# A change to a kernel

A Trainium2 kernel in raw Bass. Each change is traced through the code before it is run; then its result is given, and at the end why.

## The inputs

From the reference program:

~~~python
D_MODEL = 1024
BATCH = 1
SEQ = 1024
DEPTH = 1
CHUNK = 64
HEAD_DIM = 64
EPS = 1e-6
NEG_INF = -1e30
GDN_HEADS = D_MODEL // (2 * HEAD_DIM)
GDN_WIDTH = GDN_HEADS * HEAD_DIM
GDN_CONV = 4
SWA_Q_HEADS = D_MODEL // (2 * HEAD_DIM)
SWA_KV_HEADS = SWA_Q_HEADS // 4
SWA_WIDTH = SWA_Q_HEADS * HEAD_DIM
SWA_KV_WIDTH = SWA_KV_HEADS * HEAD_DIM
SWA_WINDOW = 128
SWA_WIN_CHUNKS = -(-SWA_WINDOW // CHUNK)
REL_BUCKETS = 32
REL_MAX_DIST = 128
MIX_WIDTH = GDN_WIDTH + SWA_WIDTH
IN_SIZES = (GDN_WIDTH, GDN_WIDTH, GDN_WIDTH, GDN_WIDTH, GDN_HEADS, GDN_HEADS, SWA_WIDTH, SWA_KV_WIDTH, SWA_KV_WIDTH)
IN_WIDTH = 4 * GDN_WIDTH + 2 * GDN_HEADS + SWA_WIDTH + 2 * SWA_KV_WIDTH
PEER_HEADS = 8
PEER_NKEYS = 128
PEER_EXPERTS = PEER_NKEYS * PEER_NKEYS
PEER_TOPK = 16
PEER_KEY_HALF = 128
PEER_BLOCK = 128
PLE_DIM = 256
kernel_name = 'hybrid_gdn_swa_peer_block'
_drawn_inputs = setup_inputs
def setup_inputs(seed: int = 0) -> dict:
    key = jax.random.key(seed)
    ks = jax.random.split(key, 21)
    f32 = jnp.float32
    L = DEPTH
    def nrm(k, shape, scale):
        return jax.random.normal(k, shape, f32) * scale
    def gain(k, shape):
        return 1.0 + 0.05 * jax.random.normal(k, shape, f32)
    return {
        'x': nrm(ks[0], (BATCH, SEQ, D_MODEL), 1.0),
        'p': nrm(ks[1], (DEPTH, BATCH, SEQ, PLE_DIM), 1.0),
        'g_mix': gain(ks[2], (L, D_MODEL)),
        'w_in': nrm(ks[3], (L, D_MODEL, IN_WIDTH), D_MODEL ** -0.5),
        'gdn_conv_w': nrm(ks[4], (L, GDN_CONV, 3 * GDN_WIDTH), GDN_CONV ** -0.5),
        'gdn_a_log': jnp.log(jax.random.uniform(ks[5], (L, GDN_HEADS), f32, 1.0, 16.0)),
        'gdn_dt_bias': jnp.log(jnp.expm1(jax.random.uniform(ks[6], (L, GDN_HEADS), f32, 1e-3, 0.1))),
        'gdn_norm_g': gain(ks[7], (L, HEAD_DIM)),
        'swa_q_norm_g': gain(ks[8], (L, HEAD_DIM)),
        'swa_k_norm_g': gain(ks[9], (L, HEAD_DIM)),
        'swa_sinks': nrm(ks[10], (L, SWA_Q_HEADS), 0.5),
        'rel_bias': nrm(ks[11], (REL_BUCKETS, SWA_Q_HEADS), 0.1),
        'w_out': nrm(ks[12], (L, MIX_WIDTH, D_MODEL), MIX_WIDTH ** -0.5),
        'g_ffn': gain(ks[13], (L, D_MODEL)),
        'peer_w_query': nrm(ks[14], (L, D_MODEL, PEER_HEADS * 2 * PEER_KEY_HALF), D_MODEL ** -0.5),
        'peer_sub_keys': nrm(ks[15], (L, 2, PEER_HEADS, PEER_NKEYS, PEER_KEY_HALF), PEER_KEY_HALF ** -0.5),
        'peer_u': nrm(ks[16], (L, PEER_EXPERTS, D_MODEL), D_MODEL ** -0.5),
        'peer_v': nrm(ks[17], (L, PEER_EXPERTS, D_MODEL), 0.3),
        'g_ple': gain(ks[18], (L, D_MODEL)),
        'ple_w_gate': nrm(ks[19], (L, D_MODEL, D_MODEL), D_MODEL ** -0.5),
        'ple_w_proj': nrm(ks[20], (L, PLE_DIM, D_MODEL), PLE_DIM ** -0.5),
    }
def setup_inputs(seed=0):
    import zlib
    import numpy as np
    out = dict(_drawn_inputs(seed))
    spreads = {}
    factors = {'swa_q_norm_g': 5.724,
     'swa_k_norm_g': 5.395,
     'swa_sinks': 8.0,
     'rel_bias': 3.615,
     'g_ple': 6.711}
    for name, (base, spread) in spreads.items():
        noise = np.random.default_rng([zlib.crc32(name.encode()), seed]).standard_normal(out[name].shape)
        drawn = base * np.exp(spread * noise) if base else spread * noise
        out[name] = __import__('jax').numpy.asarray(drawn.astype(out[name].dtype))
    for name, factor in factors.items():
        out[name] = (out[name] * factor).astype(out[name].dtype)
    return out
~~~

## The kernel

This version passes the check below. Parts that the changes do not touch are left out, as marked.

~~~python
from contextlib import ExitStack
import numpy as np
import concourse.bass as bass
from concourse import mybir
ALU = mybir.AluOpType
ACT = mybir.ActivationFunctionType
AX = mybir.AxisListType
F32 = mybir.dt.float32
U32 = mybir.dt.uint32
P = 128
D = 1024
DC = D // P
SEQ = 1024
NT = SEQ // P
# ... lines 15 to 20 left out
TOKW = 2832 - QKV
# ... lines 22 to 28 left out
RELS = 320
PLE = 256
PH = 8
NKEYS = 128
TOPK = 16
NHH = 2 * PH
SLOTS = PH * TOPK
G = 8
NG = SLOTS // G
QCOL = 256
NQ = PH * 2 * 128 // QCOL
# ... lines 40 to 51 stand in the diff
    n = np.abs(rel)
    large = exact + (np.log(np.maximum(n, 1) / exact) / np.log(REL_MAX_DIST / exact) * (half - exact)).astype(np.int32)
    return (rel > 0).astype(np.int32) * half + np.where(n < exact, n, np.minimum(large, half - 1)).astype(np.int32)
def constants():
    c = np.zeros((P, C_ALL), np.float32)
    i = np.arange(P)
    row, col = i[:, None], i[None, :]
# ... lines 59 to 65 left out
    for l in range(LEVELS):
        at = C_LEVEL + l * P
        c[:, at:at + P] = (row >> (l + 1) == col >> (l + 1)) & ((col >> l) & 1 == 1) & ((row >> l) & 1 == 0)
    w = np.arange(WIN)[None, :]
    seen = np.where(row < CHUNK, w < 2 * CHUNK, w >= CHUNK)
# ... lines 71 to 76 stand in the diff
                 swa_sinks, rel_bias, w_out, g_ffn, peer_w_query, peer_sub_keys, peer_u, peer_v, g_ple, ple_w_gate,
# ... lines 78 to 80 left out
    sub_keys, table_u, table_v = peer_sub_keys[0], peer_u[0], peer_v[0]
# ... lines 82 to 86 left out
    with ExitStack() as ctx:
        def signal(name):
            return ctx.enter_context(nc.semaphore(name))
# ... lines 90 to 123 left out
        c_pT_ready = signal("c_pT_ready")
# ... lines 125 to 138 stand in the diff
        v_landed = [signal(f"v_landed{u}") for u in range(G)]
        weights_ready = signal("weights_ready")
        diag_ready = signal("diag_ready")
# ... lines 142 to 145 left out
        vector_front = signal("vector_front")
# ... lines 147 to 197 left out
        scores_ready = signal("scores_ready")
# ... lines 199 to 219 left out
        xb_ready = signal("xb_ready")
        vector_step = signal("vector_step")
        wait_carrier = signal("wait_carrier")
        def sb(where, name, shape, dt=F32):
            return where.enter_context(nc.sbuf_tensor(name, shape, dt))
        bank = [ctx.enter_context(nc.psum_tensor(f"bank{i}", [P, 512], F32)) for i in range(6)]
        acc = ctx.enter_context(nc.psum_tensor("expert_sum", [P, D], F32))
        cst = sb(ctx, "constants", [P, C_ALL])
        ident = cst[:, C_ID:C_ID + P]
# ... lines 229 to 240 left out
        with ExitStack() as a_ctx:
# ... lines 242 to 249 left out
            a_cv = [sb(a_ctx, f"conv_sum{u}", [P, SEQ]) for u in range(2)]
# ... lines 251 to 275 stand in the diff
            vcur = sb(b_ctx, "values_here", [P, P])
        def part(kb, cols):
            return arena[:, int(kb * KB):int(kb * KB) + cols]
# ... lines 279 to 287 left out
        amT = part(37.25, 8 * P).rearrange("p (s n) -> p s n", n=P)
# ... lines 289 to 295 stand in the diff
        nwT, u_sb, v_new, o_inter = knT, part(27.25, GW), part(29.25, GW), part(0, GW)
# ... lines 297 to 302 left out
        h1 = part(11.25, D)
        n2T = part(15.25, D).rearrange("p (c n) -> p c n", n=P)
        h_junk = part(0, D)
        qr = [part(19.25 + u, QCOL) for u in range(2)]
# ... lines 307 to 313 stand in the diff
        ctop = part(7, SLOTS).rearrange("p (h k) -> p h k", k=TOPK)
        cidx = part(7.5, SLOTS).rearrange("p (h k) -> p h k", k=TOPK).bitcast(U32)
        chalf = part(8, SLOTS).rearrange("p (h k) -> p h k", k=TOPK).bitcast(U32)
        chalf_f = part(8.5, 2 * SLOTS).rearrange("p (f s) -> p f s", f=2)
        e_half = part(9.5, 2 * SLOTS).rearrange("p (f s) -> p f s", f=2)
# ... lines 319 to 360 left out
        def _(sp):
# ... lines 362 to 364 left out
            with nc.allow_non_contiguous_dma("vectors of parameters, a few KB, loaded once"):
                sp.dma_start(g_mix_c[:], g_mix[0].rearrange("(c p) -> p c", p=P)).then_inc(g_mix_loaded, 16)
                w_in_v = w_in.rearrange("(c p) n -> p c n", p=P)
                for n in range(3):
                    cols = slice(n * 512, min(n * 512 + 512, TOKW))
# ... lines 370 to 413 left out
            sp.dma_start(bias_t[:], bass.AP(tensor=rel_dram.tensor, offset=WIN - 1 - CHUNK,
                                            ap=[[RELS - 1, P], [P * RELS, NH], [1, WIN]])).then_inc(bias_loaded, 16)
# ... lines 416 to 419 left out
            def experts_store(t):
                sp.wait_ge(h2_ready, (t + 1) * 2)
                sp.dma_start(h2_dram[bass.ds(t * P, P), :], h2_sb[:]).then_inc(h2_stored, 16)
            def front_loads(t):
                at = bass.ds(t * P, P)
                sp.wait_ge(vector_front, t)
                sp.sem_inc(wait_carrier)
                sp.dma_start(qkv_in, conv_dram.rearrange("(c p) n -> p c n", p=P)[:, :, at]).then_inc(qkv_loaded, 16)
                sp.dma_start(tokp, tok_dram[at, :]).then_inc(tok_loaded, 16)
                for i in range(NQ):
# ... lines 430 to 434 left out
                    if i >= 2:
                        sp.wait_ge(query_mm, t * NQ + i - 1)
# ... lines 437 to 444 left out
            sp.wait_ge(vector_front, NT)
            sp.wait_ge(h2_stored, 16 * (NT - 2))
            sp.dma_start(g_ple_b, g_ple.broadcast_to([P, D])).then_inc(c_gain_loaded, 16)
# ... lines 448 to 458 left out
            for u in range(2):
# ... lines 460 to 504 stand in the diff
                return nc.scalar.activation(out_, in_, func, **kw)
# ... lines 506 to 510 left out
            def token_out(t, u, more=True):
                act.wait_ge(a_nT_ready, (t + u + 1) * 2)
                nc.scalar.copy(a_nT[:, :, bass.ds((t + u) * P, P)], a_nTt[u][:]).then_inc(a_nT_copied, 1)
                for n, width in enumerate((512, 512, TOKW - 1024)):
# ... lines 515 to 517 left out
                    nc.scalar.copy(a_tok[u][:, n * 512:n * 512 + width], bank[2 + n][:, 0:width]).then_inc(a_tok_ready, 1)
# ... lines 519 to 530 left out
            def channel_pair(ct):
                for u in range(2):
                    for half in range(2):
                        act.wait_ge(a_channels_mm, (ct + u) * 2 + half + 1)
                        nc.scalar.copy(a_in[u][:, CONV - 1 + half * 512:CONV - 1 + half * 512 + 512],
                                            bank[2 * u + half][:, :]).then_inc(a_in_ready, 1)
# ... lines 537 to 540 left out
            for b in range(4):
                act.wait_ge(keys_T, b + 1)
                half, h0 = b // 2, (b % 2) * 4
                nc.scalar.copy(keysT[:].rearrange("p (h f) n -> p f h n", f=2)[:, half, h0:h0 + 4, :],
                               bank[4 + b % 2][:, :].rearrange("p (h n) -> p h n", n=P)).then_inc(keysT_ready, 1)
            for h in range(NH):
                act.wait_ge(rel_mm, h + 1)
                nc.scalar.copy(rel_rows[:, h, :], bank[4 + h % 2][:, 0:RELS]).then_inc(rel_rows_ready, 1)
# ... lines 549 to 606 left out
            def piece8(t):
# ... lines 608 to 620 left out
                nc.scalar.copy(mixT[:, 0:4, :].rearrange("p s n -> p (s n)"), bank[0][:, :]).then_inc(mix_ready, 1)
# ... lines 622 to 632 left out
            def piece11(t):
                act.wait_ge(av_mm, t + 1)
                nc.scalar.copy(mixT[:, 4:8, :].rearrange("p s n -> p (s n)"), bank[5][:, :]).then_inc(mix_ready, 1)
# ... lines 636 to 639 left out
            def normed_T(t):
                for i in range(2):
                    act.wait_ge(n2_T, 2 * t + i + 1)
                    nc.scalar.copy(n2T[:, 4 * i:4 * i + 4, :].rearrange("p s n -> p (s n)"), bank[2 + i][:, :]).then_inc(n2T_ready, 1)
            def query_pair(t, pair):
                for u in range(2):
                    act.wait_ge(query_mm, NQ * t + 2 * pair + u + 1)
                    nc.scalar.copy(qr[u], bank[4 - u][:, 0:QCOL]).then_inc(qr_ready, 1)
                for u in range(2):
                    act.wait_ge(qr_T, NQ * t + 2 * pair + u + 1)
                    nc.scalar.copy(qrT[u].rearrange("p s n -> p (s n)"),
                                   bank[(5, 2)[u]][:, 0:QCOL]).then_inc(qrT_ready, 1)
                for u in range(2):
                    act.wait_ge(score_mm, NQ * t + 2 * pair + u + 1)
                    at = 2 * (2 * pair + u)
                    nc.scalar.copy(scores[:, at:at + 2, :].rearrange("p s n -> p (s n)"),
                                   bank[u][:, 0:QCOL]).then_inc(scores_ready, 1)
            def piece_gate(t, cols=slice(0, SLOTS)):
                act.wait_ge(gate_arg, 1 if cols.stop == EARLY * G else t + 2)
                f(gate_new[:, cols], gate_new[:, cols], ACT.Exp).then_inc(gate_exp, 1)
            pieces = [lambda t: (piece0(t), piece1(t)), decays_of, lambda t: (piece2(t), piece3(t)),
                      lambda t: (level(t, 1), level(t, 2)), lambda t: (level(t, 3), level(t, 4)), piece6,
                      lambda t: (attention_norm(t), piece8(t)), lambda t: (piece9(t), piece10(t)),
# ... lines 663 to 690 stand in the diff
                else:
# ... lines 692 to 701 left out
            def gate_half(k, n):
                act.wait_ge(h1_mm, 2 * NT + 2 * k + n + 1)
                act.wait_ge(c_gated, k)
# ... lines 705 to 711 stand in the diff
                elif g == NG - 1:
                    pass
# ... lines 714 to 716 left out
                else:
# ... lines 718 to 724 stand in the diff
                gate_half(NT - 1, n)
        @block.tensor
        def _(pe):
            def mm(out_, lhsT, rhs, start=True, stop=True, **kw):
                return nc.tensor.matmul(out_, lhsT, rhs, start=start, stop=stop, **kw)
# ... lines 730 to 739 left out
            def project_tile(t, u):
                first = isinstance(t, int) and t + u == 0
# ... lines 742 to 784 left out
            for h in range(NH):
                if h >= 2:
                    pe.wait_ge(rel_rows_ready, h - 1)
                mm(bank[4 + h % 2][:, 0:RELS], rel_sb[:, h:h + 1].broadcast_to([REL_BUCKETS, P]),
                   cst[0:REL_BUCKETS, C_REL:C_REL + RELS]).then_inc(rel_mm, 1)
# ... lines 790 to 793 left out
            pe.wait_ge(a_in_ready, QKV // P * 2)
            def piece0(t):
                pe.wait_ge(vector_front, t)
                pe.wait_ge(qkv_loaded, (t + 1) * 16)
                for c in range(QKV // P):
                    last = turn(bank[c // 4][:, (c % 4) * P:(c % 4) * P + P], qkv_in[:, c, :])
                    if c % 4 == 3:
                        last.then_inc(qkv_tok, 1)
# ... lines 802 to 944 left out
            def piece12(t):
                fill(2)
                pe.wait_ge(xb_ready, t + 1)
# ... lines 948 to 953 left out
            def query_pair(t, pair):
                n = NQ * t + 2 * pair
                for u in range(2):
                    fill(1)
                    pe.wait_ge(wq_loaded[u], 8 * (QKV // P) + 16 * (NQ // 2) * t + 16 * pair + 16)
                    for c in range(DC):
                        last = mm(bank[4 - u][:, 0:QCOL], n2T[:, c, :], wq[u][:, c, :], c == 0, c == DC - 1)
                    last.then_inc(query_mm, 1)
                for u in range(2):
                    fill(1)
                    pe.wait_ge(qr_ready, n + u + 1)
                    for s in range(2):
                        last = turn(bank[(5, 2)[u]][:, s * P:s * P + P], qr[u][:, s * P:s * P + P])
                    last.then_inc(qr_T, 1)
                for u in range(2):
                    fill(1)
                    pe.wait_ge(qrT_ready, n + u + 1)
                    pe.wait_ge(scores_ready, n - 1 + u if pair else NQ * t)
                    for s in range(2):
                        last = mm(bank[u][:, s * P:s * P + P], qrT[u][:, s, :], keysT[:, 2 * (2 * pair + u) + s, :])
                    last.then_inc(score_mm, 1)
            pieces = [piece0, piece1, lambda t: (piece2(t), piece3(t)), lambda t: (level(t, 1), level(t, 2)),
                      lambda t: (level(t, 3), level(t, 4)), lambda t: (piece6(t), piece7(t, 0), piece7(t, 1)), piece8,
                      lambda t: (piece9(t), piece10(t)), lambda t: (piece11(t), project_out(1)),
                      lambda t: (piece12(t), query_pair(t, 0)), lambda t: query_pair(t, 1), lambda t: query_pair(t, 2),
                      lambda t: query_pair(t, 3), lambda t: None, lambda t: None]
            def add_h1(t):
                pe.wait_ge(h2_ready, t * 2)
# ... lines 982 to 1011 stand in the diff
# ... lines 1012 to 1014 left out
            def turn_rows(k):
                pe.wait_ge(xb_ready, NT + k + 1)
# ... lines 1017 to 1021 left out
            def gate(k, n):
# ... lines 1023 to 1028 left out
            def project_p(k, n):
                pe.wait_ge(c_pT_ready, k + 1)
                for c in range(PLE // P):
                    last = mm(bank[(5, 2)[n]][:, :], c_pT[:, c, :], wp_sb[:, c, n * 512:n * 512 + 512],
                              c == 0, c == PLE // P - 1)
# ... lines 1034 to 1041 stand in the diff
                if g == NG - 1:
                    turn_p(NT - 1)
                elif g % 2:
                    turn_p(k)
                    turn_rows(k)
                    gate(k, 0)
                elif g:
# ... lines 1049 to 1056 stand in the diff
            for n in range(2):
                gate(NT - 1, n)
        @block.vector
        def _(dve):
            v = nc.vector
            counted = [0]
            def steps(t):
                counted[0] += 1
                return counted[0]
# ... lines 1066 to 1071 left out
            with dve.Fori(0, NT // 2) as pair:
                t = pair * 2
                for u in range(2):
                    dve.wait_ge(row_squares, t + u + 1)
                    mean_to_ms(a_rs[:, u:u + 1], a_ss[:, u:u + 1], D).then_inc(mean_square, 1)
# ... lines 1077 to 1079 left out
                    v.tensor_scalar(a_n[u][:], a_x[u][:], a_rs[:, u:u + 1], None, ALU.mult).then_inc(a_n_ready, 1)
                    for i in range(2):
                        dve.wait_ge(a_turned, (t + u) * 2 + i + 1)
                        v.tensor_tensor(a_nTt[u][:, 4 * i:4 * i + 4, :], bank[i][:, :].rearrange("p (c n) -> p c n", n=P),
                                             per_head(g_mix_c[:, 4 * i:4 * i + 4], 4, P), ALU.mult).then_inc(a_nT_ready, 1)
            dve.wait_ge(taps_loaded, 16 * CONV)
            with dve.Fori(0, QKV // P // 2) as pair:
                ct = pair * 2
                for u in range(2):
                    dve.wait_ge(a_in_ready, (ct + u + 1) * 2)
                    for k in range(CONV):
                        tap = conv_c[:, k, bass.ds(ct + u, 1)]
                        if k == 0:
                            ins = v.tensor_scalar(a_cv[u][:], a_in[u][:, k:k + SEQ], tap, None, ALU.mult)
                        else:
                            dve.wait_ge(a_conv_sum, (ct + u) * CONV + k)
                            ins = v.scalar_tensor_tensor(a_cv[u][:], a_in[u][:, k:k + SEQ], tap, a_cv[u][:], ALU.mult, ALU.add)
                        ins.then_inc(a_conv_sum, 1)
# ... lines 1098 to 1306 left out
            def top16(t, values, tops, indices):
                first = slice(0, 8)
# ... lines 1309 to 1314 left out
                dve.sem_inc(wait_carrier)
# ... lines 1316 to 1320 left out
                dve.sem_inc(wait_carrier)
# ... lines 1322 to 1326 left out
                dve.sem_inc(wait_carrier)
# ... lines 1328 to 1332 left out
                dve.sem_inc(wait_carrier)
# ... lines 1334 to 1337 left out
            def best_pair(t, pair):
                dve.wait_ge(scores_ready, NQ * t + 2 * pair + 2)
                dve.sem_inc(wait_carrier)
# ... lines 1341 to 1343 left out
                for i in both:
                    last = v.tensor_tensor(cand[:, i, :].rearrange("p (a b) -> p a b", b=TOPK),
                                           vtop[:, 2 * i, :].unsqueeze(2).broadcast_to([P, TOPK, TOPK]),
                                           vtop[:, 2 * i + 1, :].unsqueeze(1).broadcast_to([P, TOPK, TOPK]), ALU.add)
                last.then_inc(vector_step, 1)
                dve.wait_ge(vector_step, steps(t))
                dve.sem_inc(wait_carrier)
# ... lines 1351 to 1356 stand in the diff
                for half in range(2):
                    if half == 0:
                        ins = v.tensor_scalar(chalf[:, hs, :], cidx[:, hs, :], 4, None, ALU.logical_shift_right)
                    else:
                        ins = v.tensor_scalar(chalf[:, hs, :], cidx[:, hs, :], TOPK - 1, None, ALU.bitwise_and)
                    ins.then_inc(vector_step, 1)
# ... lines 1363 to 1387 stand in the diff
                dve.wait_ge(gate_exp, 1 if h1 == 2 else t + 2)
                v.reduce_sum(g_sum[:, h0:h1], by_head, AX.X).then_inc(vector_step, 1)
                dve.wait_ge(vector_step, steps(t))
                v.reciprocal(g_inv[:, h0:h1], g_sum[:, h0:h1]).then_inc(vector_step, 1)
                dve.wait_ge(vector_step, steps(t))
                v.tensor_tensor(by_head, by_head, per_head(g_inv[:, h0:h1], h1 - h0, TOPK), ALU.mult).then_inc(signal_done, 1)
            pieces = [lambda t: (piece0(t), piece1(t)), decays_of, lambda t: (piece2(t), piece3(t)),
                      lambda t: (level(t, 1), level(t, 2)), lambda t: (level(t, 3), level(t, 4)),
                      lambda t: (level(t, 5), piece7(t, 0), piece7(t, 1)), lambda t: (attention_norm(t), piece8(t)),
# ... lines 1397 to 1451 stand in the diff
                if q == 1:
                    best_pair(0, 2)
# ... lines 1454 to 1467 stand in the diff
                dve.wait_ge(root, 5 * NT + k + 1)
# ... lines 1469 to 1471 left out
                v.scalar_tensor_tensor(c_n, ple_rows(k), c_rs, g_ple_b, ALU.mult, ALU.mult).then_inc(xb_ready, 1)
# ... lines 1473 to 1475 left out
            def result(k):
# ... lines 1477 to 1479 left out
                for n in range(2):
                    half = slice(n * 512, n * 512 + 512)
                    last = v.tensor_tensor(c_o[k % 2][:, half], c_e[:, half], bank[(5, 2)[n]][:, :], ALU.mult)
                last.then_inc(c_gated, 1)
                dve.wait_ge(c_gated, k + 1)
# ... lines 1485 to 1493 stand in the diff
                    normed_rows(0)
                elif g % 2:
                    if k:
                        result(k - 1)
# ... lines 1498 to 1504 stand in the diff
_INS = ["x", "p", "g_mix", "w_in", "gdn_conv_w", "gdn_a_log", "gdn_dt_bias", "gdn_norm_g", "swa_q_norm_g", "swa_k_norm_g",
# ... lines 1506 to 1520 left out
~~~

## The check

Each version is built for the chip and then run in the instruction-level simulator with its race detector on. The run must end, and the outputs must be finite and agree with the reference within bounds. A version can fail by a data race, a semaphore race, a deadlock, NaN or inf, wrong values, a read of memory that it has not written, or a refusal by the build. The simulator fills memory that was never written with NaN and refuses most reads of bytes that still belong to an earlier tile.

## Change 1, to the kernel above

~~~diff
--- before.py
+++ after.py
@@ -40,12 +40,17 @@
 LEAST = -3.0e38
 NP = NT * NG
 EARLY = 2 * TOPK // G
+B = 64
+NB = P // B
+PAIRS = G // NB
+GP = G // 2
 C_ID, C_TRIL, C_BLOCK, C_ONES, C_CH0, C_CH1 = (P * i for i in range(6))
 C_LEVEL = 6 * P
 C_WIN = C_LEVEL + LEVELS * P
 C_IOTA = C_WIN + WIN
 C_REL = C_IOTA + TOPK
-C_ALL = C_REL + RELS
+C_REP = C_REL + RELS
+C_ALL = C_REP + B
 def t5_bucket(rel):
     half = REL_BUCKETS // 2
     exact = half // 2
@@ -71,6 +76,7 @@
     c[:, C_WIN:C_WIN + WIN] = np.where(seen, 0.0, MASKED)
     c[:, C_IOTA:C_IOTA + TOPK] = np.arange(TOPK)
     rel = np.arange(RELS) - (WIN - 1)
+    c[:, C_REP:C_REP + B] = row % B == col[:, :B]
     c[:REL_BUCKETS, C_REL:C_REL + RELS] = t5_bucket(rel)[None, :] == np.arange(REL_BUCKETS)[:, None]
     return c
 def block_kernel(nc, x, p, g_mix, w_in, gdn_conv_w, gdn_a_log, gdn_dt_bias, gdn_norm_g, swa_q_norm_g, swa_k_norm_g,
@@ -125,14 +131,17 @@
         c_proj_mm = signal("c_proj_mm")
         c_gated = signal("c_gated")
         gelu = signal("gelu")
-        ids_taken = signal("ids_taken")
-        first_ids_ready = signal("first_ids_ready")
-        first_ids_taken = signal("first_ids_taken")
-        inputs_ready = signal("inputs_ready")
+        eid_ready = signal("eid_ready")
+        ids_mm = signal("ids_mm")
+        ids_ready = signal("ids_ready")
+        first_gates = signal("first_gates")
+        gates_mm = signal("gates_mm")
+        gates_out = signal("gates_out")
+        rows_mm = signal("rows_mm")
+        rows_ready = signal("rows_ready")
         h2_stored = signal("h2_stored")
         h1_added = signal("h1_added")
         h2_ready = signal("h2_ready")
-        group_ids_ready = signal("group_ids_ready")
         u_used = signal("u_used")
         u_landed = [signal(f"u_landed{u}") for u in range(G)]
         v_used = signal("v_used")
@@ -251,25 +260,24 @@
             a_out = [sb(a_ctx, f"conv_out{u}", [P, SEQ]) for u in range(2)]
         with ExitStack() as b_ctx:
             KB = 256
-            arena = sb(b_ctx, "arena", [P, 49 * KB + 64])
+            arena = sb(b_ctx, "arena", [P, 45 * KB + 64])
             wq = [sb(b_ctx, f"w_query{u}", [P, DC, QCOL]) for u in range(2)]
             u_ring = sb(b_ctx, "u_rows", [P, G, D])
             v_ring = sb(b_ctx, "v_rows", [P, G, D])
             xb_new = sb(b_ctx, "ffn_in_new", [P, D])
-            xb = sb(b_ctx, "ffn_in", [P, D])
-            diag = sb(b_ctx, "weight_diagonals", [P, G, P])
+            xb = sb(b_ctx, "ffn_in", [P, NB, D])
+            diag = sb(b_ctx, "weight_diagonals", [P, 2, G, B])
             h2_sb = xb_new
             w_out_sb = sb(b_ctx, "w_out_sb", [P, DC, D])
             keysT = sb(b_ctx, "keys_by_channel", [P, NHH, P])
             g_ffn_b = sb(b_ctx, "g_ffn_rows", [P, D])
             eid_new = sb(b_ctx, "expert_id_new", [P, SLOTS])
-            eid = sb(b_ctx, "expert_id", [P, SLOTS], U32)
+            eid = sb(b_ctx, "expert_id", [P, 2, SLOTS], U32)
             gate_new = sb(b_ctx, "gate_new", [P, SLOTS])
-            gate = sb(b_ctx, "gate", [P, SLOTS])
-            hid = sb(b_ctx, "hidden", [P, SLOTS])
-            gel = sb(b_ctx, "gelu", [P, SLOTS])
-            act_w = sb(b_ctx, "expert_weight", [P, SLOTS])
-            ids = sb(b_ctx, "group_ids", [P, 4, G], U32)
+            gate = sb(b_ctx, "gate", [P, 2, SLOTS])
+            hid = sb(b_ctx, "hidden", [P, 2, G])
+            gel = sb(b_ctx, "gelu", [P, 2, G])
+            act_w = sb(b_ctx, "expert_weight", [P, 2, G])
             state = sb(b_ctx, "gdn_state", [P, 4, HD])
             kwin = sb(b_ctx, "key_window", [P, WIN])
             vprev = sb(b_ctx, "values_before", [P, P])
@@ -289,7 +297,7 @@
         square = part(37.25, 8 * P)
         qkT = part(41.25, 8 * P).rearrange("p (s n) -> p s n", n=P)
         gdiag = part(41.25, 8 * P).rearrange("p (s n) -> p s n", n=P)
-        mixT = part(45.25, 8 * P).rearrange("p (s n) -> p s n", n=P)
+        mixT = part(37.25, 8 * P).rearrange("p (s n) -> p s n", n=P)
         invT = part(11.25, 8 * P).rearrange("p (s n) -> p s n", n=P)
         step_x = part(15.25, 8 * P).rearrange("p (s n) -> p s n", n=P)
         inv = decT
@@ -307,7 +315,7 @@
         qrT = [part(21.25 + u, QCOL).rearrange("p (s n) -> p s n", n=P) for u in range(2)]
         scores = part(25.25, NHH * P).rearrange("p (s n) -> p s n", n=P)
         cand = part(33.25, PH * 256).rearrange("p (h n) -> p h n", n=256)
-        onehot = part(41.25, 2 * D).rearrange("p (h k a) -> p h k a", h=PH, k=TOPK)
+        onehot = part(41.25, D).rearrange("p (h k a) -> p h k a", h=PH // 2, k=TOPK)
         vtop = part(4, NHH * TOPK).rearrange("p (s k) -> p s k", k=TOPK)
         itop = part(5, NHH * TOPK).rearrange("p (s k) -> p s k", k=TOPK).bitcast(U32)
         itop_f = part(6, NHH * TOPK).rearrange("p (s k) -> p s k", k=TOPK)
@@ -460,45 +468,32 @@
                 sp.wait_ge(rows_stored[u], 16 * NT)
         @block.gpsimd
         def _(pool):
-            def take_ids(t):
-                pool.wait_ge(vector_front, t + 1)
-                pool.sem_inc(wait_carrier)
-                nc.gpsimd.tensor_copy(eid[:], eid_new[:]).then_inc(ids_taken, 1)
-                pool.wait_ge(ids_taken, t + 1)
+            def id_of(q, j):
+                e, g = divmod(q, NG)
+                return eid[:, e % 2, g * G + j:g * G + j + 1]
             def gather_u(q, pair):
                 if q:
                     pool.wait_ge(u_used, (q - 1) * G + 2 * pair + 2)
                     pool.sem_inc(wait_carrier)
                 for j in range(2 * pair, 2 * pair + 2):
                     nc.gpsimd.indirect_dma_start(
-                        u_ring[:, j, :], None, table_u, bass.IndirectOffsetOnAxis(ids[:, q % 4, j:j + 1], 0)).then_inc(u_landed[j], 16)
+                        u_ring[:, j, :], None, table_u, bass.IndirectOffsetOnAxis(id_of(q, j), 0)).then_inc(u_landed[j], 16)
             def gather_v(q, pair):
                 if q:
-                    pool.wait_ge(v_used, (q - 1) * G + 2 * pair + 2)
+                    pool.wait_ge(v_used, (q - 1) * PAIRS + pair + 1)
                     pool.sem_inc(wait_carrier)
                 for j in range(2 * pair, 2 * pair + 2):
                     nc.gpsimd.indirect_dma_start(
-                        v_ring[:, j, :], None, table_v, bass.IndirectOffsetOnAxis(ids[:, q % 4, j:j + 1], 0)).then_inc(v_landed[j], 16)
-            pool.wait_ge(first_ids_ready, 1)
-            nc.gpsimd.tensor_copy(eid[:, 0:EARLY * G], eid_new[:, 0:EARLY * G]).then_inc(first_ids_taken, 1)
-            pool.wait_ge(first_ids_taken, 1)
+                        v_ring[:, j, :], None, table_v, bass.IndirectOffsetOnAxis(id_of(q, j), 0)).then_inc(v_landed[j], 16)
             for q in range(NP):
                 e, g = divmod(q, NG)
-                late = g == 0 and e > 0
-                if late:
-                    for pair in range(G // 2):
-                        gather_v(q - 1, pair)
-                if late or q == EARLY:
-                    take_ids(e)
-                nc.gpsimd.tensor_copy(ids[:, q % 4, :], eid[:, g * G:g * G + G]).then_inc(group_ids_ready, 1)
-                pool.wait_ge(group_ids_ready, q + 1)
-                pool.sem_inc(wait_carrier)
-                for pair in range(G // 2):
-                    if q and not late:
-                        gather_v(q - 1, pair)
+                if q == 0 or q == EARLY or (e and g == 0):
+                    pool.wait_ge(ids_ready, 1 if q == 0 else e + 2)
+                    pool.sem_inc(wait_carrier)
+                for pair in range(PAIRS):
                     gather_u(q, pair)
-            for pair in range(G // 2):
-                gather_v(NP - 1, pair)
+                for pair in range(PAIRS):
+                    gather_v(q, pair)
         @block.scalar
         def _(act):
             def f(out_, in_, func, **kw):
@@ -663,28 +658,47 @@
                       lambda t: (piece11(t), piece12(t)), lambda t: (normed_T(t), query_pair(t, 0)),
                       lambda t: query_pair(t, 1), lambda t: query_pair(t, 2), lambda t: query_pair(t, 3),
                       lambda t: None, piece_gate]
+            def take_ids(t, n, cols):
+                act.wait_ge(ids_mm, n)
+                nc.scalar.copy(eid[:, t % 2, cols], bank[4][:, cols]).then_inc(ids_ready, 1)
+            def take_gates(t, n, cols):
+                act.wait_ge(gates_mm, n)
+                nc.scalar.copy(gate[:, t % 2, cols], bank[4][:, SLOTS + cols.start:SLOTS + cols.stop]).then_inc(gates_out, 1)
+            def take_rows(t):
+                for b in range(NB):
+                    if t:
+                        act.wait_ge(u_used, t * SLOTS - NB + b + 1)
+                    for n in range(2):
+                        act.wait_ge(rows_mm, 2 * NB * t + 2 * b + n + 1)
+                        nc.scalar.copy(xb[:, b, n * 512:n * 512 + 512], bank[2 * b + n][:, :]).then_inc(rows_ready, 1)
             def experts(q):
-                cols = (q % NG) * G
-                act.wait_ge(u_used, q * G + G)
-                f(gel[:, cols:cols + G], hid[:, cols:cols + G], ACT.Gelu).then_inc(gelu, 1)
-                act.wait_ge(weights_ready, q + 1)
-                for j in range(G):
-                    if q:
-                        act.wait_ge(v_used, (q - 1) * G + j + 1)
-                    f(diag[:, j, :], ident, ACT.Copy, scale=act_w[:, cols + j:cols + j + 1]).then_inc(diag_ready, 1)
+                for half in range(2):
+                    cols = slice(half * GP, half * GP + GP)
+                    act.wait_ge(u_used, q * G + cols.stop)
+                    f(gel[:, q % 2, cols], hid[:, q % 2, cols], ACT.Gelu).then_inc(gelu, 1)
+            first, rest, whole = slice(0, EARLY * G), slice(EARLY * G, SLOTS), slice(0, SLOTS)
             for piece in pieces[:9]:
                 piece(0)
             normed_T(0)
-            for pair in range(3):
+            for pair in range(4):
                 query_pair(0, pair)
-            piece_gate(0, slice(0, EARLY * G))
-            query_pair(0, 3)
-            for q in range(1, (NT - 1) * NG):
-                experts(q - 1)
+            take_rows(0)
+            piece_gate(0, first)
+            take_ids(0, 1, first)
+            take_gates(0, 1, first)
+            for q in range((NT - 1) * NG):
+                experts(q)
                 if q == 1:
-                    piece_gate(0, slice(EARLY * G, SLOTS))
+                    piece_gate(0, rest)
+                    take_ids(0, 2, rest)
+                    take_gates(0, 2, rest)
                 for i in front_piece(q):
                     pieces[i](q // NG + 1)
+                if q % NG == NG - 2:
+                    take_ids(q // NG + 1, q // NG + 3, whole)
+                    take_gates(q // NG + 1, q // NG + 3, whole)
+                if q % NG == NG - 1:
+                    take_rows(q // NG + 1)
             def gate_norm(k):
                 if k == NT - 1:
                     act.wait_ge(h2_ready, 2 * NT)
@@ -705,7 +719,7 @@
                 f(c_e[:, n * 512:n * 512 + 512], bank[3 + n][:, :], ACT.Sigmoid).then_inc(c_gate, 1)
             act.wait_ge(vector_front, NT)
             for g in range(NG):
-                experts((NT - 1) * NG + g - 1)
+                experts((NT - 1) * NG + g)
                 k = (g - 1) // 2
                 if g == 0:
                     gate_norm(0)
@@ -718,7 +732,6 @@
                     if k + 1 < NT - 1:
                         gate_norm(k + 1)
                     gate_half(k, 1)
-            experts(NP - 1)
             gate_norm(NT - 1)
             gate_T(NT - 1)
             for n in range(2):
@@ -982,30 +995,65 @@
                 for n in range(2):
                     last = mm(acc[:, n * 512:n * 512 + 512], ident, h1[:, n * 512:n * 512 + 512], True, False)
                 last.then_inc(h1_added, 1)
+            def to_pairs(dst, src, cols):
+                for b in range(NB):
+                    for s in range(NB):
+                        last = mm(bank[4][s * B:s * B + B, dst + cols.start + b:dst + cols.stop:NB], ident[:, b * B:b * B + B],
+                                  src[:, cols.start + s:cols.stop:NB])
+                return last
+            def ids_to_pairs(n, cols):
+                pe.wait_ge(eid_ready, n)
+                to_pairs(0, eid_new, cols).then_inc(ids_mm, 1)
+            def gates_to_pairs(cols):
+                to_pairs(SLOTS, gate_new, cols).then_inc(gates_mm, 1)
+            def rows_to_pairs(t):
+                pe.wait_ge(xb_ready, t + 1)
+                pe.wait_ge(scores_ready, NQ * (t + 1))
+                for b in range(NB):
+                    for n in range(2):
+                        for s in range(NB):
+                            last = mm(bank[2 * b + n][s * B:s * B + B, :], ident[:, b * B:b * B + B],
+                                      xb_new[:, n * 512:n * 512 + 512])
+                        last.then_inc(rows_mm, 1)
             def expert_slots(q):
                 t, g = divmod(q, NG)
                 if g == 0:
                     add_h1(t)
-                for j in range(G):
-                    pe.wait_ge(v_landed[j], (q + 1) * 16)
-                    pe.wait_ge(diag_ready, q * G + j + 1)
+                for pair in range(PAIRS):
+                    for b in range(NB):
+                        pe.wait_ge(v_landed[pair * NB + b], (q + 1) * 16)
+                    pe.wait_ge(diag_ready, 2 * q + (pair * NB) // GP + 1)
                     for n in range(2):
-                        last = mm(acc[:, n * 512:n * 512 + 512], diag[:, j, :], v_ring[:, j, n * 512:n * 512 + 512],
-                                  False, g == NG - 1 and j == G - 1)
+                        for b in range(NB):
+                            last = mm(acc[b * B:b * B + B, n * 512:n * 512 + 512], diag[:, q % 2, pair * NB + b, :],
+                                      v_ring[:, pair * NB + b, n * 512:n * 512 + 512], False,
+                                      g == NG - 1 and pair == PAIRS - 1)
                     last.then_inc(v_used, 1)
-                    yield
-            slots = iter(())
             def fill(n):
-                for _ in range(n):
-                    next(slots, None)
+                pass
             pe.wait_ge(rel_rows_ready, NH)
+            first, rest, whole = slice(0, EARLY * G), slice(EARLY * G, SLOTS), slice(0, SLOTS)
             for piece in pieces:
                 piece(0)
-            for q in range(1, (NT - 1) * NG):
-                slots = expert_slots(q - 1)
+            rows_to_pairs(0)
+            ids_to_pairs(1, first)
+            pe.wait_ge(first_gates, 1)
+            gates_to_pairs(first)
+            for q in range((NT - 1) * NG):
+                t = q // NG + 1
                 for i in front_piece(q):
-                    pieces[i](q // NG + 1)
-                fill(G)
+                    pieces[i](t)
+                if q == 1:
+                    ids_to_pairs(3, rest)
+                    pe.wait_ge(vector_front, 1)
+                    gates_to_pairs(rest)
+                if q % NG == NG - 2:
+                    ids_to_pairs(2 * t + 3, whole)
+                    pe.wait_ge(vector_front, t + 1)
+                    gates_to_pairs(whole)
+                if q % NG == NG - 1:
+                    rows_to_pairs(t)
+                expert_slots(q)
             def turn_p(k):
                 pe.wait_ge(rows_in[k % 2], ple_loaded(k))
                 pe.wait_ge(c_gated, k)
@@ -1034,8 +1082,6 @@
                 last.then_inc(c_proj_mm, 1)
             pe.wait_ge(vector_front, NT)
             for g in range(NG):
-                slots = expert_slots((NT - 1) * NG + g - 1)
-                fill(G)
                 if g == 1:
                     pe.wait_ge(c_w_loaded, 32)
                 k = (g - 1) // 2
@@ -1049,8 +1095,7 @@
                     project_p(k, 0)
                     project_p(k, 1)
                     gate(k, 1)
-            slots = expert_slots(NP - 1)
-            fill(G)
+                expert_slots((NT - 1) * NG + g)
             for n in range(2):
                 project_p(NT - 1, n)
             turn_rows(NT - 1)
@@ -1351,6 +1396,7 @@
                 top16(t, [cand[:, i, :] for i in both], [ctop[:, i, :] for i in both], [cidx[:, i, :] for i in both])
             def pick(t, h0, nh):
                 hs, cols = slice(h0, h0 + nh), slice(h0 * TOPK, (h0 + nh) * TOPK)
+                fill(2)
                 key_numbers = itop_f[:, 2 * h0:2 * (h0 + nh), :]
                 v.tensor_copy(key_numbers, itop[:, 2 * h0:2 * (h0 + nh), :]).then_inc(vector_step, 1)
                 dve.wait_ge(vector_step, steps(t))
@@ -1363,25 +1409,26 @@
                     dve.wait_ge(vector_step, steps(t))
                     v.tensor_copy(chalf_f[:, half, cols], chalf[:, hs, :].rearrange("p h k -> p (h k)")).then_inc(vector_step, 1)
                     dve.wait_ge(vector_step, steps(t))
-                    v.tensor_tensor(onehot[:, hs].rearrange("p h k a -> p (h k) a"),
+                    v.tensor_tensor(onehot[:, 0:nh].rearrange("p h k a -> p (h k) a"),
                                     cst[:, C_IOTA:C_IOTA + TOPK].unsqueeze(1).broadcast_to([P, nh * TOPK, TOPK]),
                                     chalf_f[:, half, cols].unsqueeze(2).broadcast_to([P, nh * TOPK, TOPK]),
                                     ALU.is_equal).then_inc(vector_step, 1)
                     dve.wait_ge(vector_step, steps(t))
                     by_half = key_numbers.rearrange("p (h f) k -> p f h k", f=2)[:, half]
-                    v.tensor_tensor(onehot[:, hs], onehot[:, hs], by_half.unsqueeze(2).broadcast_to([P, nh, TOPK, TOPK]),
+                    v.tensor_tensor(onehot[:, 0:nh], onehot[:, 0:nh], by_half.unsqueeze(2).broadcast_to([P, nh, TOPK, TOPK]),
                                     ALU.mult).then_inc(vector_step, 1)
                     dve.wait_ge(vector_step, steps(t))
-                    v.reduce_sum(e_half[:, half, cols], onehot[:, hs].rearrange("p h k a -> p (h k) a"),
+                    v.reduce_sum(e_half[:, half, cols], onehot[:, 0:nh].rearrange("p h k a -> p (h k) a"),
                                  AX.X).then_inc(vector_step, 1)
                     dve.wait_ge(vector_step, steps(t))
-                dve.wait_ge(ids_taken, t)
+                if t:
+                    dve.wait_ge(ids_mm, t + 1)
                 ins = v.scalar_tensor_tensor(eid_new[:, cols], e_half[:, 0, cols], float(NKEYS), e_half[:, 1, cols],
                                              ALU.mult, ALU.add)
-                ins.then_inc(first_ids_ready if h0 == 0 else vector_step, 1)
-                if h0:
-                    dve.wait_ge(vector_step, steps(t))
+                ins.then_inc(eid_ready, 1)
             def gates(t, h0, h1, signal_done):
+                if t:
+                    dve.wait_ge(gates_mm, t + 1)
                 by_head = gate_new[:, h0 * TOPK:h1 * TOPK].rearrange("p (h k) -> p h k", k=TOPK)
                 v.tensor_tensor(by_head, ctop[:, h0:h1, :], ctop[:, h0:h1, 0:1].broadcast_to([P, h1 - h0, TOPK]),
                                 ALU.subtract).then_inc(gate_arg, 1)
@@ -1397,55 +1444,54 @@
                       lambda t: (piece9(t), piece10(t)), lambda t: (residual(t, 0), residual(t, 1), piece12(t)),
                       lambda t: None, lambda t: best_pair(t, 0), lambda t: best_pair(t, 1), lambda t: best_pair(t, 2),
                       lambda t: (best_pair(t, 3), pick(t, 0, 4)), lambda t: (pick(t, 4, 4), gates(t, 0, PH, vector_front))]
-            def publish(t):
-                dve.wait_ge(vector_front, t + 1)
-                dve.wait_ge(u_used, t * SLOTS)
-                v.tensor_copy(xb[:], xb_new[:]).then_inc(inputs_ready, 1)
-                dve.wait_ge(inputs_ready, t + 1)
-            def publish_gate(t):
-                dve.wait_ge(weights_ready, t * NG)
-                v.tensor_copy(gate[:], gate_new[:]).then_inc(vector_step, 1)
-                dve.wait_ge(vector_step, steps(t))
-            def expert_weights(q):
-                cols = slice((q % NG) * G, (q % NG) * G + G)
-                dve.wait_ge(gelu, q + 1)
-                v.tensor_tensor(act_w[:, cols], gel[:, cols], gate[:, cols], ALU.mult).then_inc(weights_ready, 1)
+            def expert_weights(q, half):
+                e, g = divmod(q, NG)
+                cols = slice(half * GP, half * GP + GP)
+                dve.wait_ge(gelu, 2 * q + half + 1)
+                v.tensor_tensor(act_w[:, q % 2, cols], gel[:, q % 2, cols], gate[:, e % 2, g * G + cols.start:g * G + cols.stop],
+                                ALU.mult).then_inc(weights_ready, 1)
+                dve.wait_ge(weights_ready, 2 * q + half + 1)
+                if q >= 2:
+                    dve.wait_ge(v_used, (q - 2) * PAIRS + (half + 1) * PAIRS // 2)
+                v.tensor_tensor(diag[:, q % 2, cols, :], cst[:, C_REP:C_REP + B].unsqueeze(1).broadcast_to([P, GP, B]),
+                                act_w[:, q % 2, cols].unsqueeze(2).broadcast_to([P, GP, B]), ALU.mult).then_inc(diag_ready, 1)
             def expert_dots(q):
+                e, g = divmod(q, NG)
+                if g == 0:
+                    dve.wait_ge(gates_out, e + 2 if e else 1)
+                if q == EARLY:
+                    dve.wait_ge(gates_out, 2)
                 for j in range(G):
+                    if g == 0 and j < NB:
+                        dve.wait_ge(rows_ready, 2 * NB * e + 2 * j + 2)
                     dve.wait_ge(u_landed[j], (q + 1) * 16)
-                    col = (q % NG) * G + j
-                    v.tensor_tensor_reduce(u_ring[:, j, :], u_ring[:, j, :], xb[:], 1.0, 0.0, ALU.mult, ALU.add,
-                                           hid[:, col:col + 1]).then_inc(u_used, 1)
-                    yield
-            dots = iter(())
+                    v.tensor_tensor_reduce(u_ring[:, j, :], u_ring[:, j, :], xb[:, j % NB, :], 1.0, 0.0, ALU.mult, ALU.add,
+                                           hid[:, q % 2, j:j + 1]).then_inc(u_used, 1)
+            def second_half(q):
+                yield
+                expert_weights(q, 1)
+                yield
+            pending = iter(())
             def fill(n):
                 for _ in range(n):
-                    next(dots, None)
+                    next(pending, None)
             def experts_out(t):
-                dve.wait_ge(v_used, (t + 1) * SLOTS)
+                dve.wait_ge(v_used, (t + 1) * SLOTS // NB)
+                if t < NT - 1:
+                    dve.wait_ge(rows_mm, 2 * NB * (t + 2))
                 for n in range(2):
                     v.tensor_copy(h2_sb[:, n * 512:n * 512 + 512], acc[:, n * 512:n * 512 + 512]).then_inc(h2_ready, 1)
-            def begin(q):
-                fill(2)
-                if q:
-                    expert_weights(q - 1)
-                e, g = divmod(q, NG)
-                if e and g == 0:
-                    publish_gate(e)
-                if e and g == 1:
-                    experts_out(e - 1)
             for piece in pieces[:10]:
                 piece(0)
             best_pair(0, 0)
             pick(0, 0, 2)
-            gates(0, 0, 2, vector_step)
-            dve.wait_ge(vector_step, steps(0))
-            v.tensor_copy(xb[:], xb_new[:])
-            v.tensor_copy(gate[:, 0:EARLY * G], gate_new[:, 0:EARLY * G]).then_inc(vector_step, 1)
-            dve.wait_ge(vector_step, steps(0))
+            gates(0, 0, 2, first_gates)
             for q in range((NT - 1) * NG):
-                dots = expert_dots(q)
-                begin(q)
+                expert_dots(q)
+                expert_weights(q, 0)
+                pending = second_half(q)
+                if q and q % NG == 0:
+                    experts_out(q // NG - 1)
                 if q == 0:
                     best_pair(0, 1)
                     pick(0, 2, 2)
@@ -1454,14 +1500,9 @@
                     best_pair(0, 3)
                     pick(0, 4, 4)
                     gates(0, 2, PH, vector_front)
-                    dve.wait_ge(vector_front, 1)
-                    v.tensor_copy(gate[:, EARLY * G:SLOTS], gate_new[:, EARLY * G:SLOTS]).then_inc(inputs_ready, 1)
-                    dve.wait_ge(inputs_ready, 1)
                 for i in front_piece(q):
                     pieces[i](q // NG + 1)
-                fill(G)
-                if q % NG == NG - 1:
-                    publish(q // NG + 1)
+                fill(2)
             def normed_rows(k):
                 dve.wait_ge(row_squares, 2 * NT + k + 1)
                 mean_to_ms(c_rs, c_ss, D).then_inc(mean_square, 1)
@@ -1485,9 +1526,11 @@
                 v.tensor_tensor(c_o[k % 2], c_o[k % 2], ple_rows(k), ALU.add).then_inc(c_out_ready, 1)
             for g in range(NG):
                 q = (NT - 1) * NG + g
-                dots = expert_dots(q)
-                begin(q)
-                fill(G)
+                expert_dots(q)
+                expert_weights(q, 0)
+                if g == 0:
+                    experts_out(NT - 2)
+                expert_weights(q, 1)
                 k = (g - 1) // 2
                 if g == 0:
                     dve.wait_ge(c_gain_loaded, 16)
@@ -1498,7 +1541,6 @@
                     take_pT(k)
                 elif k + 1 < NT - 1:
                     normed_rows(k + 1)
-            expert_weights(NP - 1)
             experts_out(NT - 1)
             normed_rows(NT - 1)
             result(NT - 1)
~~~

### Trace

1. The hunks in order.
- Constants: B=64, NB=2, PAIRS=4, GP=4, and a C_REP block of 64 columns.
- Semaphores: the ids and inputs signals go. `eid_ready`, `ids_mm`, `ids_ready`, `first_gates`, `gates_mm`, `gates_out`, `rows_mm` and `rows_ready` come.
- SBUF: arena is 4 KiB smaller, `xb` doubled, `diag` [P,2,8,64], `eid` and `gate` doubled, `hid`, `gel` and `act_w` [P,2,8], `ids` gone.
- Arena: `mixT` moves to 37.25, `onehot` is halved.
- Pool: gathers read `eid` directly.
- ACT: `take_ids` and `take_gates` read bank 4, `take_rows` reads banks 0-3, and gelu runs in halves.
- PE: `to_pairs` writes bank 4, `rows_to_pairs` writes banks 0-3, `expert_slots` runs by pairs.
- DVE: `pick`, `gates`, `expert_weights`, `expert_dots`, `experts_out`, and the tail.

2. Space per partition: arena -4096, xb +4096, diag 0, eid +512, gate +512, hid/gel/act_w 3*(64-512) = -1344, ids -128, constants +256. The net is -192 bytes. The arena ends at 45.25 KiB. `onehot` starts at 41.25 and holds 1024 floats, and the largest `nh` is 4, giving 4*16*16 = 1024. It fits.

3. Does the pair layout compute the same sum? `to_pairs` sends token b*64+i, slot 2j+s, to partition s*64+i, column 2j+b. `rows_to_pairs` puts token b*64+i on both halves of `xb[:, b]`, and `expert_dots` uses `j % NB` = b. `diag` is `row % 64 == col` times the weight, so the matmul into `acc[b*B:b*B+B]` sums s = 0 and 1 for token i. The sum is right. Output starts at partitions 0 and 64 are legal column tiles. Each `start=True` clears bits, not data (the Trainium skill, "PSUM — Partial Sum Buffer"), so strided columns written earlier survive. `acc` is seeded by `add_h1`, whose start flag is True, and all later matmuls carry False.

4. Ids counts. `pick` at tile 0 runs three times, so `eid_ready` is 1, 2, 3; tile t then ends at 2t+3. PE waits for 1, 3 and 2t+3. `ids_mm` is 1, 2, then t+2. At q=14 ACT passes n = 0+3 = 3 for tile 1. `pick(1)` waits for `ids_mm` 2. Pool waits for `ids_ready` 1 at q=0, 2 at q=4, 3 at q=16. These agree.
Can ACT overwrite `eid` parity 0 for tile 2 while tile 0's gathers still read it? `ids_mm` 4 follows PE's `v_landed` waits for tile 0, and the PE waits need diag and hence the `u_landed` waits. That closes.

5. Rings. `u_used` is (q-1)*8+2*pair+2 as before. `v_used` now counts 4 per group, and Pool waits for (q-1)*4+pair+1. `experts_out(0)` waits for 128//2 = 64 = 16*4. `diag` is rewritten at q after `v_used` (q-2)*4+2 or +4. For pair 0..3 PE waits for `diag_ready` 2q + 1, 1, 2, 2. At q=127 the wait is 256, which the two halves reach. `hid` and `gel` of parity q%2 are reused only after DVE waited on gelu for q-2. These close.

6. Rows. `take_rows(1)` waits for `u_used` 127, the last even dot of tile 0, then 128. `expert_dots(16)` waits for `rows_ready` 6 and 8, matching 4*1+2 and +4. `experts_out(0)` waits for `rows_mm` 8 before writing `h2_sb`, which is `xb_new`. The SBUF side closes.

7. Who protects banks 0-3 after `rows_to_pairs(t)`? Its matmuls wait for `scores_ready` 8(t+1), so earlier reads are done. The next writer is `piece0(t+1)`, which waits for `vector_front` t+1 and `qkv_loaded`. For t>=1 both can be met before `take_rows(t)` finishes, since `vector_front` t+1 is required already at q%16 = 14. If that piece runs at q%16 = 0, bank 0 is overwritten unordered with ACT's copy. If it runs later, `expert_slots(16t)` comes first, and its diag follows `rows_ready`. `front_piece` is left out, so this stays open. For t=0, `vector_front` 1 follows `expert_dots(0)`, which closes it.

8. Who protects bank 4 between ids and gates? The ids lie in columns 0..127 and the gates in 128..255, both in one 2 KiB bank and on all four quadrants. PE at the start:
`ids_to_pairs(1, first)`, `pe.wait_ge(first_gates, 1)`, `gates_to_pairs(first)`.
ACT:
`piece_gate(0, first)`, `take_ids(0, 1, first)`, `take_gates(0, 1, first)`.
`take_ids` waits for `ids_mm` 1 and reads `bank[4][:, cols]`. `first_gates` is raised by DVE after `gate_exp` 1, a reduce, a reciprocal and a multiply. `gate_exp` is raised by `piece_gate`, the instruction before the id copy. Does anything tie the copy to PE's next write? No: `ids_ready` is waited for only by Pool, and DVE waits for no result of that copy before `first_gates`. If ACT's copy is late, PE's gate matmul writes bank 4 while ACT reads it.

9. Do disjoint columns make this harmless? No. The Trainium skill, "PSUM — Partial Sum Buffer", says that a TensorE write and a ScalarE read of one bank and quadrant collide even at disjoint columns, and asks for a guard by bank. The page also says that the chip does not stall, and that colliding reads mostly return wrong data. A wrong id would change a gathered row.

10. Does it recur? At q=1, `ids_to_pairs(3, rest)` is followed by a wait for `vector_front` 1 and the gates matmuls. At q%16 = 14 the wait is for `vector_front` t+1. Both signals come from DVE after `gate_exp`, never after `take_ids`. The shape is the same at all 9 transfers. The opposite direction, `take_gates` before the next `ids_to_pairs`, is covered at tile starts by DVE's wait on `gates_out` ahead of diag.

11. Deadlock. At q=14 PE waits for DVE's last pick and gates, and ACT waits for PE. If the last front piece sat at q%16 = 15, DVE would need gelu from a blocked ACT. That again depends on the omitted `front_piece`. With pieces finished by 14 the chain moves: DVE at q needs only PE's slots of q-2. In `pick`, `fill(2)` also releases the second half of the weights early. In the tail, group 0 writes no bank on PE before `expert_slots(112)`, so `rows_ready` is covered.

12. `mixT` at 37.25 now overlaps `square`, `amT` and `cand`. `cand` starts after the output projection by way of the residual and scores. The uses of `square` and `amT` lie in omitted lines, so nothing is concluded.

13. Weighing. The arithmetic, counts and space hold. The printed lines leave one pair of accesses unordered on every tile: ACT's id copy out of bank 4 against PE's gate matmuls into bank 4. It is met first before q=0. Step 7 may add a same-byte race. Timing would often hide the first, since three DVE instructions stand between, but an order-based detector that treats a bank as one resource should report it. The forecast is a PSUM bank race. The doubt is whether the detector works by bank or by byte.

Verdict before the run: it fails with a data race (chance of passing: 37 in 100).

### Result

The version failed with a data race.

~~~text
PsumBankConflict: PSUM bank conflict (core 0): PE WRITE(bank4) and the earlier Activation READ(bank4) both use PSUM bank 4, partitions 0-31, and nothing orders them: the earlier instruction is Activation instruction #192 and engine PE is only synchronized with Activation instructions through #191.
Prior Instruction I-9009 : ACT TensorCopy wait:S[ids_mm]>=1 out=[dt.uint32@expert_id_set:[[256, 128], [1, 32]]] in=[dt.float32@bank4_set:[[512, 128], [1, 32]]]  update:S[ids_ready]++1
Current Instruction I-11858 :  PE Matmult wait:S[first_gates]>=1 out=[dt.float32@bank4_set+128:[[512, 64], [2, 16]]] in=[dt.float32@gate_new_set:[[128, 128], [2, 16]], dt.float32@constants_set:[[2128, 128], [1, 64]]] start_tensor_calc=True stop_tensor_calc=True tile_size=(128, 64) tile_position=(0, 0) 
~~~

## Trying a fix

Step 8 found this fault. I-9009 is `take_ids(0, 1, first)` reading `bank4`; I-11858 is the first matmul of `gates_to_pairs(first)`, waiting only for `first_gates`. The 9 gate transfers need `ids_ready`; step 7's rows and the second `take_gates` are guarded likewise.

~~~diff
--- before.py
+++ after.py
@@ -1005,5 +1005,6 @@
                 pe.wait_ge(eid_ready, n)
                 to_pairs(0, eid_new, cols).then_inc(ids_mm, 1)
-            def gates_to_pairs(cols):
+            def gates_to_pairs(n, cols):
+                pe.wait_ge(ids_ready, n)
                 to_pairs(SLOTS, gate_new, cols).then_inc(gates_mm, 1)
             def rows_to_pairs(t):
@@ -1039,7 +1040,9 @@
             ids_to_pairs(1, first)
             pe.wait_ge(first_gates, 1)
-            gates_to_pairs(first)
+            gates_to_pairs(1, first)
             for q in range((NT - 1) * NG):
                 t = q // NG + 1
+                if q % NG == 0:
+                    pe.wait_ge(rows_ready, 2 * NB * t)
                 for i in front_piece(q):
                     pieces[i](t)
@@ -1047,9 +1050,10 @@
                     ids_to_pairs(3, rest)
                     pe.wait_ge(vector_front, 1)
-                    gates_to_pairs(rest)
+                    gates_to_pairs(2, rest)
+                    pe.wait_ge(gates_out, 2)
                 if q % NG == NG - 2:
                     ids_to_pairs(2 * t + 3, whole)
                     pe.wait_ge(vector_front, t + 1)
-                    gates_to_pairs(whole)
+                    gates_to_pairs(t + 2, whole)
                 if q % NG == NG - 1:
                     rows_to_pairs(t)
~~~

Each gate transfer now follows the id copy that `ids_ready` 1, 2 or t+2 counts. ACT copies the ids before it needs any gate transfer, so no cycle arises. The `rows_ready` wait is 4t at q = 16(t-1), and ACT reaches that from finished dots, without later PE work. No space changes. What remains is the left-out `front_piece`: its pieces could still block PE at q=1 before the transfer, and the moved `mixT` may overlap a live tile. Chance of passing: 66 in 100.

The patched version passed the check.

The pass confirms that the `ids_ready` wait orders the reported pair; the patched version was not run on a chip. It cures the fault and keeps the pair layout. The `rows_ready` and `gates_out` waits guess at the left-out `front_piece` and were not tested alone. By step 7, `vector_front` 1 already covers tile 0's rows, so the `rows_ready` wait at q=0 is likely spare.

## Why change 1 failed

The rule comes from the message and the Trainium skill's PSUM page: two engines' accesses to one bank and 32-partition quadrant must be ordered, even at disjoint columns. Before the change no PSUM bank was involved: Pool copied `eid_new` into `eid`, and DVE copied `gate_new` into `gate`, both in SBUF.

On a chip such an overlap raises `PSUM_COLLISION`, and colliding reads mostly return wrong data, here expert ids. Three DVE instructions make it perhaps seldom.

The trace in hindsight. The forecast was right. Step 8 decided it, and step 9 gave the bank rule. One step is false. Step 11 says "DVE at q needs only PE's slots of q-2", but at q = 16 `experts_out(0)` waits for `v_used` 64 = 16*4, which includes the slots of q-1 = 15. Step 7 left open a second race on banks 0-3. The patched version waits for `rows_ready` at the head of the groups of each of the first seven tiles, and for the last tile step 11 shows the cover, so it lacks that race; whether the failing version has it was not shown by any run. Steps 7 and 11 rested on the omitted `front_piece`, step 12 on omitted uses of `square` and `amT`. The pass shows that the deadlock of step 11 does not occur in the patched version, and no fault from step 12's overlap was reported.

To carry over. When two transfers are packed into disjoint columns of one PSUM bank and share a 32-partition quadrant, check that the second write and the other engine's read of the first are ordered, one way or the other. A wait for an instruction issued before that read does not order them.
